# A change to a kernel

A Trainium2 kernel in Tile. Each change is traced through the code before it is run; then its result is given, and at the end why.

## The inputs

From the reference program:

~~~python
D_MODEL = 1024
BATCH = 1
SEQ = 1024
DEPTH = 1
GLA_HEADS = 4
GLA_DK = D_MODEL // 2
GLA_DV = D_MODEL
GLA_HK = GLA_DK // GLA_HEADS
GLA_HV = GLA_DV // GLA_HEADS
GLA_RANK = 16
GLA_TAU = 16.0
GLA_CHUNK = 64
SB_HEADS = 8
SB_WIDTH = D_MODEL
SB_HD = SB_WIDTH // SB_HEADS
SB_BLOCK = 128
N_BRANCH = 2
EPS = 1e-6
SPLIT_SIZES = [GLA_DK, GLA_DK, GLA_DV, GLA_DV, GLA_RANK,
               SB_WIDTH, SB_WIDTH, SB_WIDTH, SB_WIDTH, N_BRANCH * D_MODEL]
SPLIT_IDX = [int(v) for v in np.cumsum(SPLIT_SIZES)[:-1]]
IN_COLS = int(sum(SPLIT_SIZES))
kernel_name = "gla_stickbreaking_gated_hybrid"
_drawn_inputs = setup_inputs
def setup_inputs(seed: int = 0) -> dict:
    key = jax.random.key(seed)
    ks = jax.random.split(key, 12)
    f = jnp.float32
    x = jax.random.normal(ks[0], (BATCH, SEQ, D_MODEL), f)
    norm_g = 1.0 + 0.02 * jax.random.normal(ks[1], (D_MODEL,), f)
    w_in = jax.random.normal(ks[2], (D_MODEL, IN_COLS), f) * D_MODEL ** -0.5
    w_dec_up = jax.random.normal(ks[3], (GLA_RANK, GLA_DK), f) * GLA_RANK ** -0.5
    b_dec = 0.1 * jax.random.normal(ks[4], (GLA_DK,), f)
    gla_norm_g = 1.0 + 0.02 * jax.random.normal(ks[5], (GLA_HV,), f)
    w_pa = jax.random.normal(ks[6], (GLA_DV, D_MODEL), f) * GLA_DV ** -0.5
    w_pb = jax.random.normal(ks[7], (SB_WIDTH, D_MODEL), f) * SB_WIDTH ** -0.5
    b_gate = 0.01 * jax.random.normal(ks[8], (N_BRANCH * D_MODEL,), f)
    w_o = jax.random.normal(ks[9], (D_MODEL, D_MODEL), f) * D_MODEL ** -0.5
    final_g = 1.0 + 0.02 * jax.random.normal(ks[10], (D_MODEL,), f)
    return {"x": x, "norm_g": norm_g, "w_in": w_in, "w_dec_up": w_dec_up, "b_dec": b_dec,
            "gla_norm_g": gla_norm_g, "w_pa": w_pa, "w_pb": w_pb, "b_gate": b_gate,
            "w_o": w_o, "final_g": final_g}
def setup_inputs(seed=0):
    import zlib
    import numpy as np
    out = dict(_drawn_inputs(seed))
    spreads = {}
    factors = {'norm_g': 3.724, 'b_dec': 4.247, 'gla_norm_g': 23.771, 'b_gate': 27.805, 'final_g': 8.518}
    for name, (base, spread) in spreads.items():
        noise = np.random.default_rng([zlib.crc32(name.encode()), seed]).standard_normal(out[name].shape)
        drawn = base * np.exp(spread * noise) if base else spread * noise
        out[name] = __import__('jax').numpy.asarray(drawn.astype(out[name].dtype))
    for name, factor in factors.items():
        out[name] = (out[name] * factor).astype(out[name].dtype)
    return out
~~~

## The kernel

This version passes the check below. Parts that the changes do not touch are left out, as marked.

~~~python
import math
from contextlib import ExitStack
import concourse.bass as bass
import concourse.tile as tile
from concourse import mybir
from concourse._compat import with_exitstack
from concourse.masks import make_identity
F32 = mybir.dt.float32
F32R = mybir.dt.float32r
AF = mybir.ActivationFunctionType
ALU = mybir.AluOpType
PSUM = bass.MemoryType.PSUM
P = 128
T = 1024
D = 1024
KB = D // P
NT = T // P
HALF = 512
EPS = 1e-6
GLA_H = 4
SB_H = 8
DV = 256
CH = 64
NCH = T // CH
TAU = 16.0
RANK = 16
C_GQ, C_GK, C_GV, C_GG, C_GR = 0, 512, 1024, 2048, 3072
C_SQ, C_SK, C_SV, C_SG, C_MA, C_MB = 3088, 4112, 5136, 6160, 7184, 8208
SB_PLAN = [(0, 0), (0, 0), (0, 0), (0, 1), (0, 0), (0, 0), (1, 0), (0, 1)]
BANKS = {"pp": 3, "z": 2}
WARM = (13, 10)
EDGE = 224
SCRATCH = 1024
class Line:
    def __init__(self, items):
        self.items = list(items)
    def run(self, n=None):
        while self.items and (n is None or n > 0 or not self.items[0][1]):
            f, unit = self.items.pop(0)
            f()
            if unit and n is not None:
                n -= 1
class Pairs:
    def __init__(self, jobs):
        self.jobs = [j() for j in jobs]
        self.at = 0
        for j in self.jobs[:2]:
            j["load"]()
        for s in range(3):
            self.jobs[0]["split"][s]()
    def run(self, n=None):
        while self.at < 7 * len(self.jobs) and (n is None or n > 0):
            i, u = divmod(self.at, 7)
            nxt = self.jobs[i + 1] if i + 1 < len(self.jobs) else None
            if u == 0:
                self.jobs[i]["split"][3]()
            elif nxt and u in (2, 4, 6):
                nxt["split"][u // 2 - 1]()
            if u == 1 and i + 2 < len(self.jobs):
                self.jobs[i + 2]["load"]()
            self.jobs[i]["unit"](u)
            self.at += 1
            if n is not None:
                n -= 1
@with_exitstack
def hybrid_layer(ctx: ExitStack, tc: tile.TileContext, x, norm_g, w_in, w_up, b_dec,
                 gla_g, w_pa, w_pb, b_gate, w_o, final_g, out):
    nc = tc.nc
    x2 = x[0]
    o2 = out[0]
    inv_sqrt = 1.0 / math.sqrt(P)
    edge = ctx.enter_context(tc.tile_pool(name="edge", bufs=1, side="right"))
    edge.tile([P, EDGE // 4], F32, tag="edge", name="edge")
    const = ctx.enter_context(tc.tile_pool(name="const", bufs=1))
    dram = ctx.enter_context(tc.tile_pool(name="dram", bufs=1, space=bass.MemoryType.DRAM))
    ps = ctx.enter_context(tc.tile_pool(name="ps", bufs=2, space=PSUM))
    sw = ctx.enter_context(tc.tile_pool(name="sw", bufs=3, reuse_waits="tile"))
    ev = ctx.enter_context(tc.tile_pool(name="ev", bufs=5, reuse_waits="tile"))
    hp = ctx.enter_context(tc.tile_pool(name="hp", bufs=1, side="right", reuse_waits="tile"))
    def dram_set(nm, count, shape, dt=F32):
        return [dram.tile(shape, dt, tag=f"{nm}{i}", name=f"d_{nm}{i}") for i in range(count)]
    d_q, d_k = (dram_set(nm, SB_H, [P, 2, T]) for nm in "qk")
    d_v = dram_set("v", SB_H, [P, NT, 2, P])
    d_sg = dram_set("sg", SB_H, [P, T])
    d_osb = dram_set("osb", SB_H, [P, T])
    d_gq, d_gk, d_e1, d_e2 = (dram_set(nm, GLA_H, [P, T]) for nm in ("gq", "gk", "e1", "e2"))
    d_gv = dram_set("gv", GLA_H, [P, NT, 2, DV])
    d_gg = dram_set("gg", GLA_H, [P, 2, T])
    d_ogl = dram_set("ogl", GLA_H, [P, 2, T])
    d_ga, d_gb, d_ma = (dram_set(nm, KB, [P, T]) for nm in ("ga", "gb", "ma"))
    d_a21 = dram_set("a21", 2, [P, 4, HALF])
    ident = const.tile([P, P], F32, tag="ident", name="ident")
    make_identity(nc, ident)
    warm = ps.tile([P, HALF], F32, tag="av", name="warm", bufs=1)
    def keep_warm(n):
        for _ in range(n):
            nc.tensor.matmul(warm[:, 0:P], ident, ident, start=True, stop=True)
    keep_warm(WARM[0])
    nhalf = const.tile([P, 1], F32, tag="nhalf", name="nhalf")
    nc.gpsimd.memset(nhalf, -0.5)
    vcol = const.tile([P, 22], F32, tag="vcol", name="vcol")
    def load_cols(vrow):
        nc.sync.dma_start(vrow[0:16, :], b_gate.rearrange("(c p) -> c p", p=P))
        nc.sync.dma_start(vrow[16:20, :], b_dec.rearrange("(c p) -> c p", p=P))
        nc.sync.dma_start(vrow[20:22, :], gla_g.rearrange("(c p) -> c p", p=P))
        pt = ps.tile([P, HALF], F32, tag="tr", name="vcol_ps")
        nc.tensor.transpose(pt[:, 0:22], vrow, ident[0:22, 0:22])
        nc.vector.tensor_copy(vcol, pt[:, 0:22])
    def split(src, hi, lo, eng=nc.vector):
        nc.scalar.activation(hi, src, AF.Copy)
        eng.tensor_sub(lo, src, hi.bitcast(F32))
    def half(n):
        return slice(n * HALF, (n + 1) * HALF)
    def raw_tile():
        return sw.tile([P, KB, DV], F32, tag="raw", name="raw", bufs=2)
    def w_tile(s):
        return sw.tile([P, KB, P], F32R, tag="w" + s, name="w" + s)
    def load_w(w, c0, eng=nc.vector):
        raw = raw_tile()[:, :, 0:P]
        nc.sync.dma_start(raw, w[:, c0:c0 + P].rearrange("(k p) c -> p k c", p=P))
        hi, lo = w_tile("h"), w_tile("l")
        split(raw, hi, lo, eng)
        return hi, lo
    def load_w256(w, c0):
        raw = raw_tile()
        nc.sync.dma_start(raw, w[:, c0:c0 + DV].rearrange("(k p) c -> p k c", p=P))
        res = []
        for i in range(2):
            hi, lo = (w_tile(s).rearrange("p k c -> p (k c)").rearrange("p (k c) -> p k c", c=DV) for s in "hl")
            split(raw[:, 4 * i:4 * i + 4], hi, lo)
            res.append((hi, lo))
        return res
    def proj_t(w, quads, n, tag="pp"):
        whi, wlo = w
        pt = ps.tile([P, HALF], F32, tag=tag, name=tag, bufs=BANKS[tag])
        for kb in range(KB):
            q = quads[n, kb % 2]
            h_, l_ = q[0][:, kb // 2], q[1][:, kb // 2]
            nc.tensor.matmul(pt, whi[:, kb], h_, start=kb == 0, stop=False)
            nc.tensor.matmul(pt, whi[:, kb], l_, start=False, stop=False)
            nc.tensor.matmul(pt, wlo[:, kb], h_, start=False, stop=kb == KB - 1)
        return pt
    def proj_n(ws, quads, tb, n=DV):
        pt = ps.tile([P, HALF], F32, tag="pp", name="pp", bufs=3)
        cs = slice(tb % 4 * P, (tb % 4 + 1) * P)
        for kb in range(KB):
            q = quads[tb // 4, kb % 2]
            h_, l_ = q[0][:, kb // 2, cs], q[1][:, kb // 2, cs]
            whi, wlo = ws(kb)
            nc.tensor.matmul(pt[:, 0:n], h_, whi, start=kb == 0, stop=False)
            nc.tensor.matmul(pt[:, 0:n], h_, wlo, start=False, stop=False)
            nc.tensor.matmul(pt[:, 0:n], l_, whi, start=False, stop=kb == KB - 1)
        return pt[:, 0:n]
    def rows_of(ws):
        return lambda kb: (ws[kb // 4][0][:, kb % 4], ws[kb // 4][1][:, kb % 4])
    def rstd_of(ssq, inv_n, r):
        nc.vector.tensor_scalar(r, ssq, inv_n, EPS, op0=ALU.mult, op1=ALU.add)
        nc.gpsimd.tensor_tensor(r, r, nhalf, op=ALU.pow)
    def pair_job(w, c0, evict):
        t = {}
        def load():
            raw = raw_tile()
            nc.sync.dma_start(raw, w[:, c0:c0 + DV].rearrange("(k p) c -> p k c", p=P))
            b = raw.rearrange("p (j two) (e c) -> p two e j c", two=2, c=P)
            tt = sw.tile([P, 4, 4, P], F32, tag="tt", name="tt", bufs=1)
            t2, t1, t3, t4 = (tt[:, i] for i in range(4))
            nc.gpsimd.tensor_sub(t1, b[:, 0, 1], b[:, 0, 0])
            nc.gpsimd.tensor_sub(t2, b[:, 1, 1], t1)
            nc.gpsimd.tensor_sub(t3, b[:, 1, 1], b[:, 0, 1])
            nc.gpsimd.tensor_sub(t4, b[:, 1, 0], t2)
            t["b"], t["tt"] = b, tt
        def two(nm, src):
            hi, lo = (w_tile(s).rearrange("p k c -> p (k c)").rearrange("p (e j c) -> p e j c", e=2, c=P)
                      for s in "hl")
            split(src, hi, lo)
            for e in range(2):
                t[nm[e]] = (hi[:, e], lo[:, e])
        def b22():
            hi, lo = (sw.tile([P, 4, P], F32R, tag="d" + s, name="d" + s, bufs=1) for s in "hl")
            split(t["b"][:, 1, 1], hi, lo)
            t["B22"] = hi, lo
        splits = [lambda: two(("B11", "B21"), t["b"][:, :, 0]), lambda: two(("T2", "T1"), t["tt"][:, 0:2]),
                  b22, lambda: two(("T3", "T4"), t["tt"][:, 2:4])]
        def product(bank, b, a, first=False):
            if first:
                t[bank] = ps.tile([P, HALF], F32, tag="pp", name="pp", bufs=3)
            pt, (bh, bl), (ah, al) = t[bank], t[b], comb[a]
            for j in range(4):
                nc.tensor.matmul(pt, bh[:, j], ah[:, j], start=first and j == 0, stop=False, skip_group_check=True)
                nc.tensor.matmul(pt, bh[:, j], al[:, j], start=False, stop=False, skip_group_check=True)
                nc.tensor.matmul(pt, bl[:, j], ah[:, j], start=False, stop=j == 3, skip_group_check=True)
        def keep(nm, bank):
            t[nm] = ev.tile([P, HALF], F32, tag="f", name="f")
            nc.scalar.activation(t[nm], t[bank], AF.Copy)
        def unit(u):
            if u == 0:
                product("x", "B11", "A11", first=True)
                keep("s1", "x")
            elif u == 1:
                product("y", "B21", "A12", first=True)
                evict(0, 0, t["y"], t["s1"])
            elif u == 2:
                product("x", "T2", "S2")
                keep("s2", "x")
            elif u == 3:
                product("z", "T1", "S1", first=True)
                keep("s5", "z")
            elif u == 4:
                product("x", "T3", "S3")
                evict(1, 1, t["x"], t["s5"])
            elif u == 5:
                product("z", "B22", "S4")
                evict(1, 0, t["z"], t["s2"])
            else:
                product("x", "T4", "A22")
                evict(0, 1, t["x"], None)
        return lambda: {"load": load, "split": splits, "unit": unit}
    def total(bank, add):
        if add is None:
            return bank
        nc.vector.tensor_add(add, bank, add)
        return add
    def stage():
        return ev.tile([P, 2, HALF], F32R, tag="o", name="o", bufs=3)
    def quarter(pool, nm, tag):
        return tuple(pool.tile([P, 4, HALF], F32R, tag=tag + s, name=nm + s, bufs=1) for s in "hl")
    SIDE = {(0, 0): "a11", (0, 1): "a12", (1, 1): "a22"}
    def quads_in(last_pool, nm):
        q = {k: quarter(hp, nm + tag, tag) for k, tag in SIDE.items()}
        q[1, 0] = quarter(last_pool, nm + "a21", "a21")
        return q
    s_ctx = ExitStack()
    sp = s_ctx.enter_context(tc.tile_pool(name="sp", bufs=1, side="right", reuse_waits="tile"))
    SLOTS = ["s2h", "s2l", "s1h", "s1l", "s3h", "s3l", "s4h", "s4l"]
    def slot(i, shape, name, dt=F32):
        n = math.prod(shape[1:])
        return (sp.tile([P, 4, HALF], dt, tag=SLOTS[i], name=name, bufs=1)
                .rearrange("p a b -> p (a b)")[0:shape[0], 0:n])
    a21_ctx = ExitStack()
    a21p = a21_ctx.enter_context(tc.tile_pool(name="a21p", bufs=1, side="right", reuse_waits="tile"))
    hq = quads_in(a21p, "h")
    comb = {"A11": hq[0, 0], "A12": hq[0, 1], "A22": hq[1, 1]}
    rcode = const.tile([P, NT, RANK], F32, tag="rcode", name="rcode")
    VR = DV + RANK
    vst = {}
    def store_v(key, i, tb):
        st = vst.pop((key, tb // 2)) if tb % 2 else None
        if st is not None:
            for e in range(2):
                nc.sync.dma_start(d_v[2 * i + e][:, tb - 1:tb + 1], st[:, :, :, e * P:(e + 1) * P].bitcast(F32))
    def v_stage(key, tb):
        if tb % 2 == 0:
            vst[key, tb // 2] = (stage().rearrange("p a b -> p (a b)")
                                 .rearrange("p (t s c) -> p t s c", t=2, s=2))
        return vst[key, tb // 2][:, tb % 2]
    with tc.tile_pool(name="p0", bufs=3, reuse_waits="tile") as p0:
        gb = p0.tile([P, D], F32, tag="gb", name="gb", bufs=1)
        xts, xpair = {}, {}
        def load_x(tb):
            if tb % 2 == 0:
                xpair[tb // 2] = slot(tb // 2, [P, 2 * D], "xt")
            xts[tb] = xpair[tb // 2][:, tb % 2 * D:(tb % 2 + 1) * D]
            nc.sync.dma_start(xts[tb], x2[tb * P:(tb + 1) * P, :])
        load_x(0)
        nc.sync.dma_start(gb, norm_g.partition_broadcast(P))
        def load_vr(i):
            raw = raw_tile().rearrange("p a b -> p (a b)")[:, 0:4 * VR].rearrange("p (k c) -> p k c", c=VR)
            hi, lo = (slot(4 + 2 * i + s, [P, 4 * VR], "vw", F32R).rearrange("p (k c) -> p k c", c=VR)
                      for s in range(2))
            rows = w_in[4 * i * P:(4 * i + 4) * P, :]
            nc.sync.dma_start(raw[:, :, 0:DV], rows[:, C_SV:C_SV + DV].rearrange("(k p) c -> p k c", p=P))
            nc.sync.dma_start(raw[:, :, DV:VR], rows[:, C_GR:C_GR + RANK].rearrange("(k p) c -> p k c", p=P))
            return raw, hi, lo
        xss, rs = {}, {}
        def norm_a(tb):
            ssq = p0.tile([P, 1], F32, tag="ssq", name="ssq")
            xs = xss[tb] = p0.tile([P, D], F32, tag="xs", name="xs")
            nc.scalar.activation(xs, xts[tb], AF.Square, accum_out=ssq)
            r = rs[tb] = p0.tile([P, 1], F32, tag="r", name="r")
            rstd_of(ssq, 1.0 / D, r)
        def norm_b(tb):
            nc.vector.scalar_tensor_tensor(xss[tb], xts.pop(tb), rs.pop(tb), gb,
                                           op0=ALU.mult, op1=ALU.mult)
        ws0 = [load_vr(0), load_vr(1)]
        for tb in range(1, NT):
            load_x(tb)
        def first_v(tb):
            pt = proj_n(rows_of(ws0), hq, tb, VR)
            st = v_stage(0, tb)
            split(pt[:, 0:DV], st[:, 0], st[:, 1])
            store_v(0, 0, tb)
            nc.vector.tensor_copy(rcode[:, tb], pt[:, DV:VR])
        def turn_x(tb):
            xs = xss.pop(tb).rearrange("p (j two c) -> p two j c", two=2, c=P)
            for g in range(2):
                pt = ps.tile([P, HALF], F32, tag="tr", name="tr")
                for j in range(4):
                    nc.tensor.transpose(pt[:, j * P:(j + 1) * P], xs[:, g, j], ident)
                cs = slice(tb % 4 * P, (tb % 4 + 1) * P)
                q = hq[tb // 4, g]
                split(pt.rearrange("p (a b) -> p a b", a=4), q[0][:, :, cs], q[1][:, :, cs])
# ... lines 302 to 319 left out
        load_cols(p0.tile([22, P], F32, tag="vrow", name="vrow", bufs=1))
    v_ctx = ExitStack()
    vw = v_ctx.enter_context(tc.tile_pool(name="vw", bufs=2, reuse_waits="tile"))
    vws, vraw = {}, {}
    def v_load(c0, key):
        vraw[key] = raw_tile()
        nc.sync.dma_start(vraw[key], w_in[:, c0:c0 + DV].rearrange("(k p) c -> p k c", p=P))
    def v_split(key, i):
        hi, lo = ((vw.tile([P, 4, DV], F32R, tag="v" + s, name="v" + s) if i else
                   w_tile(s).rearrange("p k c -> p (k c)").rearrange("p (k c) -> p k c", c=DV)) for s in "hl")
        split(vraw[key][:, 4 * i:4 * i + 4], hi, lo)
        vws.setdefault(key, []).append((hi, lo))
    def v_unit(key, tb):
        nm, i = key
        st = v_stage(key, tb)
        split(proj_n(rows_of(vws[key]), hq, tb), st[:, 0], st[:, 1])
        if nm == "s":
            store_v(key, i, tb)
        elif tb % 2:
            nc.sync.dma_start(d_gv[i][:, tb - 1:tb + 1], vst.pop((key, tb // 2)).bitcast(F32))
    def ch3(a):
        return a.rearrange("p (c t) -> p c t", t=CH)
    ebl = const.tile([P, GLA_H, NCH], F32, tag="ebl", name="ebl")
# ... lines 343 to 347 left out
        for tb in range(NT):
# ... lines 349 to 353 left out
    st = Line(vline)
# ... lines 355 to 365 left out
    U = [u2[h // 2][:, h % 2 * T:(h % 2 + 1) * T] for h in range(GLA_H)]
    E = [e2[h // 2][:, h % 2 * T:(h % 2 + 1) * T] for h in range(GLA_H)]
    def stack(dst, src, rows):
        for r0, part in zip((0, 32, 64), rows):
            if part == "h":
                nc.scalar.activation(dst[r0:r0 + RANK], src, AF.Copy)
        r0 = 32 * rows.index("l")
        nc.vector.tensor_sub(dst[r0:r0 + RANK], src, dst[0:RANK].bitcast(F32))
    def code(n):
        if n == 0:
            stack(wst, wup, "hlh")
        pt = ps.tile([P, HALF], F32, tag="tr", name="tr")
        for b in range(4):
            nc.tensor.transpose(pt[0:RANK, b * P:(b + 1) * P], rcode[:, n * 4 + b], ident)
        stack(rst[:, half(n)], pt[0:RANK, :], "hhl")
    def logit(h):
        for n in range(2):
            pt = ps.tile([P, HALF], F32, tag="tr", name="tr")
            nc.tensor.matmul(pt, wst[:, h * P:(h + 1) * P], rst[:, half(n)], start=True, stop=True)
            nc.vector.tensor_scalar(U[h][:, half(n)], pt, vcol[:, 16 + h:17 + h], None, op0=ALU.add)
    def decay_a(h):
        nc.vector.scalar_tensor_tensor(E[h], U[h], -1.0, U[h], op0=ALU.mult, op1=ALU.min)
        nc.scalar.activation(E[h], E[h], AF.Exp)
    def decay_b(h):
        nc.scalar.activation(E[h], E[h], AF.Ln, bias=1.0)
        nc.vector.scalar_tensor_tensor(E[h], U[h], 0.0, E[h], op0=ALU.min, op1=ALU.subtract)
    def decay_c(h):
        nc.vector.tensor_tensor_scan(U[h], rmask, E[h], 0.0, op0=ALU.mult, op1=ALU.add)
    def decay_d(h):
        nc.scalar.activation(E[h], U[h], AF.Exp, scale=1.0 / TAU)
        nc.scalar.activation(U[h], U[h], AF.Exp, scale=-1.0 / TAU)
    def decay_e(h):
        nc.vector.tensor_copy(ebl[:, h], ch3(E[h])[:, :, CH - 1])
        nc.sync.dma_start(d_e1[h], E[h])
        nc.sync.dma_start(d_e2[h], U[h])
    f = {}
    def fresh(nm):
        f[nm] = ev.tile([P, HALF], F32, tag="f", name="f")
        return f[nm]
    def whole(nm, q, j):
        return lambda: nc.gpsimd.tensor_add(fresh(nm), q[0][:, j].bitcast(F32), q[1][:, j].bitcast(F32))
    def sum2(nm, a, b, op=ALU.subtract):
        return lambda: nc.gpsimd.tensor_tensor(fresh(nm), f[a], f[b], op=op)
    def part(nm, j):
        def go():
            if nm not in comb:
                comb[nm] = quarter(sp, nm, nm.lower())
            split(f[nm], comb[nm][0][:, j], comb[nm][1][:, j])
        return go
    line = [[] for _ in range(36)]
    for j in range(4):
        ops = [whole("a21", hq[1, 0], j), whole("a22", hq[1, 1], j), sum2("S1", "a21", "a22", ALU.add),
               whole("a11", hq[0, 0], j), sum2("S3", "a11", "a21"), sum2("S2", "S1", "a11"),
               whole("a12", hq[0, 1], j), sum2("S4", "a12", "S2")]
        for i, op in enumerate(ops):
            line[8 * j + i].append(op)
        for i, nm in ((2, "S1"), (4, "S3"), (5, "S2"), (7, "S4")):
            line[8 * j + i + 3].insert(0, part(nm, j))
    manual = ExitStack()
    manual.enter_context(tc.manual_schedule(engines={mybir.EngineType.Activation, mybir.EngineType.DVE}))
    for a in range(2):
        v_split(vjobs[0][0], a)
    st.run(1)
    for i, s in enumerate("hl"):
        nc.sync.dma_start(d_a21[i], hq[1, 0][i].bitcast(F32))
    for fn, hs in ((code, ((0,), (1,))), (logit, ((0, 1), (2, 3))), (decay_a, ((0, 1), (2, 3))),
                   (decay_b, ((0,), (1,), (2,), (3,))), (decay_c, ((0,), (1,), (2,), (3,))),
                   (decay_d, ((0,), (1,), (2,), (3,))), (decay_e, ((0, 1, 2, 3),))):
        for group in hs:
            for h in group:
                fn(h)
            st.run(1)
    for ops in line:
        for op in ops:
            op()
        st.run(1)
    manual.close()
    def qk_pair(c0, i, dst):
        def evict(J, n, bank, add):
            v = total(bank, add)
            o = stage()
            split(v, o[:, 0], o[:, 1])
            nc.sync.dma_start(dst[2 * i + J][:, :, half(n)], o.bitcast(F32))
        return pair_job(w_in, c0 + i * DV, evict)
    def gqk_pair(c0, i, scale, d_e, dst):
        def evict(J, n, bank, add):
            h = 2 * i + J
            e = ev.tile([P, HALF], F32, tag="f", name="f")
            nc.sync.dma_start(e, d_e[h][:, half(n)])
            nc.vector.scalar_tensor_tensor(e, total(bank, add), scale, e, op0=ALU.mult, op1=ALU.mult)
            nc.sync.dma_start(dst[h][:, half(n)], e)
        return pair_job(w_in, c0 + i * DV, evict)
    def silu(v, dst):
        o = stage().bitcast(F32)
        nc.scalar.activation(o[:, 0], v, AF.Sigmoid)
        nc.vector.tensor_mul(o[:, 1], v, o[:, 0])
        nc.sync.dma_start(dst, o[:, 1])
    def gg_pair(h):
        return pair_job(w_in, C_GG + h * DV,
                        lambda J, n, bank, add: silu(total(bank, add), d_gg[h][:, J, half(n)]))
    def merge_pair(c0, i, b0, dst):
        def evict(J, n, bank, add):
            eb = 2 * i + J
            o = stage().bitcast(F32)
            nc.scalar.activation(o[:, 0], total(bank, add), AF.Sigmoid, bias=vcol[:, b0 + eb:b0 + eb + 1])
            nc.sync.dma_start(dst[eb][:, half(n)], o[:, 0])
        return pair_job(w_in, c0 + i * DV, evict)
    def gla_qk(i):
        return [gqk_pair(C_GQ, i, inv_sqrt, d_e1, d_gq), gqk_pair(C_GK, i, 1.0, d_e2, d_gk)]
    st.run()
    v_ctx.close()
    a21_ctx.close()
    pairs = Pairs(gla_qk(0) + [gg_pair(0), merge_pair(C_MA, 0, 0, d_ga), gg_pair(1)] + gla_qk(1) +
                  [gg_pair(2), gg_pair(3)] +
                  [f for i in range(4) for f in (qk_pair(C_SQ, i, d_q), qk_pair(C_SK, i, d_k))] +
                  [merge_pair(C_MA, i, 0, d_ga) for i in range(1, 4)] +
                  [merge_pair(C_MB, i, 8, d_gb) for i in range(4)])
    pairs.run(24)
    gl_ctx = ExitStack()
    gv = gl_ctx.enter_context(tc.tile_pool(name="gv", bufs=2, reuse_waits="tile"))
    tri = gv.tile([P, P], F32, tag="tri", name="tri", bufs=1)
    nc.gpsimd.memset(tri, 1.0)
    nc.gpsimd.affine_select(tri, tri, pattern=[[1, P]], compare_op=ALU.is_ge, fill=0.0,
                            base=0, channel_multiplier=-1)
    am = [gv.tile([P, P], F32, tag=f"am{i}", name=f"am{i}", bufs=1) for i in range(2)]
    for a in am:
        nc.gpsimd.memset(a[CH:P, 0:CH], 0.0)
    gh, ghalf, gblk = {}, {}, {}
    steps = [(h, b) for h in range(GLA_H) for b in range(NT)]
    def split2(src, shape, tag, bufs=2):
        hi = gv.tile(shape, F32R, tag=tag + "h", name=tag + "h", bufs=bufs)
        lo = gv.tile(shape, F32R, tag=tag + "l", name=tag + "l", bufs=bufs)
        split(src, hi, lo)
        return hi, lo
    def gl_head(h):
        ends = ebl[:, h].rearrange("p (b two) -> p b two", two=2)
        fac = gv.tile([P, 3, NT, 2], F32, tag="fac", name="fac")
        nc.vector.memset(fac, 1.0)
        nc.vector.tensor_mul(fac[:, 2, :, 0], ends[:, :, 0], ends[:, :, 1])
        nc.vector.tensor_copy(fac[:, 0, :, 0], fac[:, 2, :, 0])
        nc.vector.tensor_copy(fac[:, 0, :, 1], ends[:, :, 1])
        nc.vector.tensor_copy(fac[:, 1, :, 1], ends[:, :, 0])
        gh[h] = {"fac": fac}
    def gl_half(h, m):
        if m == 0:
            gl_head(h)
        qe, q2, ke = (gv.tile([P, HALF], F32, tag=t, name=t) for t in ("qe", "q2", "ke"))
        nc.sync.dma_start(qe, d_gq[h][:, half(m)])
        nc.sync.dma_start(ke, d_gk[h][:, half(m)])
        nc.gpsimd.tensor_mul(ch3(q2), ch3(qe),
                             gh[h]["fac"][:, 1, 4 * m:4 * m + 4].rearrange("p b two -> p (b two)")
                             .unsqueeze(2).to_broadcast([P, 8, CH]))
        ghalf[h, m] = {"qe": qe, "q2": q2, "ke": ke}
    def gl_load(h, b):
        v = gv.tile([P, 2, DV], F32R, tag="v", name="v", bufs=3)
        nc.sync.dma_start(v.bitcast(F32), d_gv[h][:, b])
        g = gv.tile([P, 2, P], F32, tag="g", name="g", bufs=3)
        nc.sync.dma_start(g, d_gg[h][:, :, b * P:(b + 1) * P])
        gblk[h, b] = {"v": (v[:, 0], v[:, 1]), "g": g}
    def gl_local(h, b):
# ... lines 526 to 529 left out
        pa = ps.tile([P, HALF], F32, tag="z", name="pa")
        nc.tensor.matmul(pa[0:CH, 0:P], q["ke"][:, c:c + CH], q["q2"][:, ts], start=True, stop=True)
        nc.tensor.matmul(pa[CH:P, CH:P], q["ke"][:, c + CH:c + P], q["qe"][:, c + CH:c + P],
                         start=True, stop=True)
        nc.vector.tensor_mul(a[0:CH, 0:CH], pa[0:CH, 0:CH], tri[0:CH, 0:CH])
        nc.vector.tensor_mul(a[:, CH:P], pa[:, CH:P], tri[:, CH:P])
        t["am"] = split2(a, [P, P], "as")
        if b:
            t["qs"] = split2(q["q2"][:, ts], [P, P], "qs")
        if b + 1 < NT:
            k2 = gv.tile([P, 2, CH], F32, tag="k2", name="k2", bufs=1)
            nc.vector.tensor_mul(k2, ch3(q["ke"][:, ts]),
                                 fac[:, 0, b].unsqueeze(2).to_broadcast([P, 2, CH]))
            pt = ps.tile([P, HALF], F32, tag="tr", name="tr")
            nc.tensor.transpose(pt[:, 0:P], k2.rearrange("p two t -> p (two t)"), ident)
            t["kn"] = split2(pt[:, 0:P], [P, P], "kn")
    def mm3(dst, a, b, start=True, stop=True):
        nc.tensor.matmul(dst, a[0], b[0], start=start, stop=False)
        nc.tensor.matmul(dst, a[0], b[1], start=False, stop=False)
        nc.tensor.matmul(dst, a[1], b[0], start=False, stop=stop)
    def gl_out(h, b):
        t, st_ = gblk[h, b], gh[h]
        if b + 1 < NT:
            pu = ps.tile([P, HALF], F32, tag="z", name="pu")
            mm3(pu[:, 0:DV], t["kn"], t["v"])
        po = ps.tile([P, HALF], F32, tag="av", name="po", bufs=1)
# ... lines 556 to 558 left out
        if b == 0:
            S = st_["S"] = gv.tile([P, DV], F32, tag="S", name="S", bufs=1)
            nc.vector.tensor_copy(S, pu[:, 0:DV])
        elif b + 1 < NT:
            S = st_["S"]
            nc.vector.scalar_tensor_tensor(S, S, st_["fac"][:, 2, b, 0:1], pu[:, 0:DV],
                                           op0=ALU.mult, op1=ALU.add)
        if b + 1 < NT:
            st_["Ss"] = split2(S, [P, DV], "Ss", 1)
        on = t["on"] = gv.tile([P, DV], F32, tag="on", name="on", bufs=1)
        ssq = gv.tile([P, 1], F32, tag="ssq", name="ssq")
        nc.scalar.activation(on, po[:, 0:DV], AF.Square, accum_out=ssq)
        r = gv.tile([P, 1], F32, tag="r", name="r")
        rstd_of(ssq, 1.0 / DV, r)
        nc.vector.tensor_scalar(on, po[:, 0:DV], r, None, op0=ALU.mult)
    def gl_gate(h, b):
        t = gblk.pop((h, b))
        pt = ps.tile([P, HALF], F32, tag="tr", name="tr")
        for j in range(2):
            js = slice(j * P, (j + 1) * P)
            nc.tensor.transpose(pt[:, js], t["on"][:, js], ident)
        for j in range(2):
            js = slice(j * P, (j + 1) * P)
            nc.vector.scalar_tensor_tensor(t["g"][:, j], pt[:, js], vcol[:, 20 + j:21 + j], t["g"][:, j],
                                           op0=ALU.mult, op1=ALU.mult)
        nc.sync.dma_start(d_ogl[h][:, :, b * P:(b + 1) * P], t["g"])
# ... lines 585 to 606 left out
    sl = sl_ctx.enter_context(tc.tile_pool(name="sl", bufs=2, reuse_waits="tile"))
    qts, kts, vts = {}, {}, {}
    def load_head(h):
        kts[h] = sl.tile([P, 2, T], F32R, tag="k", name="k")
        nc.sync.dma_start(kts[h].bitcast(F32), d_k[h])
        vts[h] = sl.tile([P, NT, 2, P], F32R, tag="v", name="v")
        nc.sync.dma_start(vts[h].bitcast(F32), d_v[h])
    def load_q(h, i):
        qts[h, i] = sl.tile([P, 2, P], F32R, tag="q", name="q", bufs=3)
        nc.sync.dma_start(qts[h, i].bitcast(F32), d_q[h][:, :, i * P:(i + 1) * P])
# ... lines 617 to 622 left out
    a21b = ctx.enter_context(tc.tile_pool(name="a21b", bufs=1, side="right", reuse_waits="tile"))
    hq[1, 0] = quarter(a21b, "ha21", "a21")
    for i in range(2):
        nc.sync.dma_start(hq[1, 0][i].bitcast(F32), d_a21[i])
    sb = sr_ctx.enter_context(tc.tile_pool(name="sb", bufs=2, side="right", reuse_waits="tile"))
    bets = {}
    ebuf = [sb.tile([P, T + 64], F32, tag=f"eb{i}", name=f"eb{i}", bufs=1) for i in range(2)]
    m1 = sb.tile([P, P], F32, tag="m1", name="m1", bufs=1)
# ... lines 631 to 635 left out
    bets["first"] = sb.tile([P, T], F32, tag="be", name="be")
    abuf = [tuple(sb.tile([P, KB - 2 * i, 2 * P], F32R, tag=f"at{s}{i}", name=f"at{s}{i}", bufs=1)
# ... lines 638 to 641 left out
    def scores(h, i):
        q, k = qts.pop((h, i)), kts[h]
        L = (i + 1) * P
        off = T - L
        om = ebuf[i % 2]
        be = bets.pop("first", None)
        if be is None:
            be = sb.tile([P, T], F32, tag="be", name="be")
        bets[h, i] = be
        npc = 1 if L <= HALF else 2
        w = L // npc
        for pc in reversed(range(npc)):
            zt = ps.tile([P, HALF], F32, tag="z", name="z")
            n = max(w, 2 * P)
            ksl = slice(pc * w, pc * w + n)
            nc.tensor.matmul(zt[:, 0:n], q[:, 0], k[:, 0, ksl], start=True, stop=False)
            nc.tensor.matmul(zt[:, 0:n], q[:, 0], k[:, 1, ksl], start=False, stop=False)
            nc.tensor.matmul(zt[:, 0:n], q[:, 1], k[:, 0, ksl], start=False, stop=True)
            osl = slice(off + pc * w, off + (pc + 1) * w)
            nc.scalar.activation(om[:, osl], zt[:, 0:w], AF.Sigmoid, scale=-inv_sqrt)
            nc.scalar.activation(be[:, osl], zt[:, 0:w], AF.Sigmoid, scale=inv_sqrt)
        dg = om[:, T - P:T][:, ::-1]
        nc.vector.tensor_tensor_scan(dg, dg, m1[:, ::-1], 1.0, op0=ALU.mult, op1=ALU.max)
        if i:
            rest = om[:, off:T - P][:, ::-1]
            nc.vector.tensor_tensor_scan(rest, rest, rest, om[:, T - P:T - P + 1],
                                         op0=ALU.mult, op1=ALU.min)
        nc.gpsimd.affine_select(be[:, T - P:T], be[:, T - P:T], pattern=[[-1, P]],
                                compare_op=ALU.is_gt, fill=0.0, base=0,
                                channel_multiplier=1)
        nc.vector.tensor_mul(be[:, off:T], be[:, off:T], om[:, off + 1:T + 1])
    def turn(h, i):
        be = bets.pop((h, i))
        ath, atl = abuf[(i // 2 + 1) % 2]
        qc = slice((i % 2) * P, (i % 2 + 1) * P)
        s0 = 1 - i % 2
        nb = i + 1
        for b0 in range(0, nb, 4):
            bn = min(4, nb - b0)
            pt = ps.tile([P, HALF], F32, tag="tr", name="tr")
# ... lines 682 to 684 left out
            ss = slice(s0 + b0, s0 + b0 + bn)
            split(pt[:, 0:bn * P].rearrange("p (a b) -> p a b", a=bn),
                  ath[:, ss, qc], atl[:, ss, qc])
    def values(h, m):
        ath, atl = abuf[(m + 1) % 2]
        v = vts[h]
        gs = slice(m * DV, (m + 1) * DV)
        gate = ev.tile([P, HALF], F32, tag="f", name="f")[:, 0:DV]
        nc.sync.dma_start(gate, d_sg[h][:, gs])
        pav = ps.tile([P, HALF], F32, tag="av", name="av", bufs=1)
        ns = 2 * m + 2
        for s in range(ns):
            j = 2 * m + 1 - s
            nc.tensor.matmul(pav[:, 0:DV], v[:, j, 0], ath[:, s], start=s == 0, stop=False)
            nc.tensor.matmul(pav[:, 0:DV], v[:, j, 0], atl[:, s], start=False, stop=False)
            nc.tensor.matmul(pav[:, 0:DV], v[:, j, 1], ath[:, s], start=False, stop=s == ns - 1)
        nc.vector.tensor_mul(gate, pav[:, 0:DV], gate)
        nc.sync.dma_start(d_osb[h][:, gs], gate)
    raws = {}
    def reload_dma(srcs, key, ns=(0, 1)):
        raw = raws[key] = raw_tile().rearrange("p a b -> p (a b)")[:, 0:2 * len(ns) * HALF].rearrange(
            "p (e t) -> p e t", e=2)
        for e, s in enumerate(srcs):
            nc.sync.dma_start(raw[:, e], s[:, ns[0] * HALF:(ns[-1] + 1) * HALF])
    def reload_split(quads, key, j, ns=(0, 1)):
        raw = raws.pop(key)
        for i, n in enumerate(ns):
            for e in range(2):
                q = quads[n, e]
                split(raw[:, e, half(i)], q[0][:, j], q[1][:, j])
    ws = {}
    def load(w, c0, key):
        return (lambda: ws.__setitem__(key, load_w(w, c0)), False)
    def unit(key, quads, n, fn):
        return (lambda: fn(proj_t(ws[key], quads, n)), True)
    def ma_half(pt, eb, n):
        o = stage().bitcast(F32)
        nc.sync.dma_start(o[:, 0], d_ga[eb][:, half(n)])
        nc.vector.tensor_mul(o[:, 1], pt, o[:, 0])
        nc.sync.dma_start(d_ma[eb][:, half(n)], o[:, 1])
    oq = {}
    def gate_load(h):
        return load(w_in, C_SG + h * P, ("g", h))
    def gate(h, n):
        return unit(("g", h), hq, n, lambda pt: silu(pt, d_sg[h][:, half(n)]))
    def pa_load(eb):
        return load(w_pa, eb * P, ("a", eb))
    def pa(eb, n):
        return unit(("a", eb), oq, n, lambda pt: ma_half(pt, eb, n))
    def o_dma(n, j):
        return (lambda: reload_dma((d_ogl[j][:, 0], d_ogl[j][:, 1]), ("o", n, j), (n,)), False)
    def o_split(n, j):
        def go():
            for e in range(2):
                if (n, e) not in oq:
                    nm = f"a{n + 1}{e + 1}"
                    oq[n, e] = quarter(a21b if nm == "a21" else hp, "o" + nm, nm)
            reload_split(oq, ("o", n, j), j, (n,))
        return (go, False)
    line = [gate_load(0), gate_load(1)]
    for h in range(5):
        line += [gate_load(h + 2), gate(h, 0), gate(h, 1)]
    line += [gate(5, 0), gate_load(7), gate(6, 0), o_dma(0, 0), gate(7, 0), o_dma(0, 1), o_split(0, 0), gate(5, 1),
             o_dma(0, 2), o_split(0, 1), o_dma(0, 3), gate(6, 1), o_split(0, 2), pa_load(0), o_split(0, 3), pa_load(1),
             gate(7, 1), o_dma(1, 0), pa_load(2), pa(0, 0), o_dma(1, 1), o_split(1, 0), o_dma(1, 2), pa(1, 0),
             o_split(1, 1), o_dma(1, 3), pa(2, 0), o_split(1, 2), o_split(1, 3)]
    for eb in range(KB):
        line += ([pa(eb, 0)] if eb > 2 else []) + [pa(eb, 1)] + ([pa_load(eb + 3)] if eb + 3 < KB else [])
    st = Line(line)
    st.run(2)
    scores(0, 0)
    for s, (h, i) in enumerate(steps):
        if s + 2 < len(steps):
            load_q(*steps[s + 2])
        if i == 1 and h + 1 < SB_H:
            load_head(h + 1)
        if s + 1 < len(steps):
            scores(*steps[s + 1])
        st.run(SB_PLAN[i][0])
        turn(h, i)
        st.run(SB_PLAN[i][1])
        if i % 2:
            values(h, i // 2)
    sl_ctx.close()
    sr_ctx.close()
    pq = ctx.enter_context(tc.tile_pool(name="pq", bufs=1, reuse_waits="tile"))
    pb_ctx = ExitStack()
    pb = pb_ctx.enter_context(tc.tile_pool(name="pb", bufs=1, side="right", reuse_waits="tile"))
    bq = {k: quarter(pb, "b", f"b{k[0]}{k[1]}") for k in hq}
    def b_dma(j):
        reload_dma((d_osb[2 * j], d_osb[2 * j + 1]), j)
    mq = {}
    def pb_load(eb):
        return load(w_pb, eb * P, ("b", eb))
    def pb_unit(eb, n):
        return unit(("b", eb), bq, n, lambda pt: m_half(pt, eb, n))
    b_dma(0)
    b_dma(1)
    st.run(1)
    reload_split(bq, 0, 0)
    b_dma(2)
    st.run(1)
    reload_split(bq, 1, 1)
    b_dma(3)
    st.run(1)
    reload_split(bq, 2, 2)
    pb_load(0)[0]()
    st.run(1)
    reload_split(bq, 3, 3)
    pb_load(1)[0]()
    st.run()
    mq.update(quads_in(a21b, "m"))
    def m_half(pt, eb, n):
        o = stage().bitcast(F32)
        nc.sync.dma_start(o[:, 0], d_gb[eb][:, half(n)])
        nc.sync.dma_start(o[:, 1], d_ma[eb][:, half(n)])
        nc.vector.tensor_mul(o[:, 0], pt, o[:, 0])
        nc.vector.tensor_add(o[:, 0], o[:, 0], o[:, 1])
        q = mq[n, eb % 2]
        split(o[:, 0], q[0][:, eb // 2], q[1][:, eb // 2])
    line = []
    for eb in range(KB):
        line += ([pb_load(eb + 2)] if eb + 2 < KB else []) + [pb_unit(eb, 0), pb_unit(eb, 1)]
    Line(line).run()
    wsA = rows_of(load_w256(w_o, 0))
    fg = pq.tile([P, D], F32, tag="fg", name="fg", bufs=1)
    nc.sync.dma_start(fg, final_g.partition_broadcast(P))
    xA = pq.tile([P, NT, DV], F32, tag="xA", name="xA", bufs=1)
    nc.sync.dma_start(xA, x2[:, 0:DV].rearrange("(b p) c -> p b c", p=P))
    ssq = pq.tile([P, NT, 3], F32, tag="ssq", name="ssq", bufs=1)
    pb_ctx.close()
    po = ctx.enter_context(tc.tile_pool(name="po", bufs=2, side="right", reuse_waits="tile"))
    wB = [[po.tile([P, D - DV], F32R, tag=f"wo{s}{k}", name=f"wo{s}{k}", bufs=1) for k in range(KB)]
          for s in "hl"]
    ygA = po.tile([P, NT, DV], F32, tag="ygA", name="ygA", bufs=1)
    for kb in range(KB):
        raw = raw_tile().rearrange("p a b -> p (a b)")[:, 0:D - DV]
        nc.sync.dma_start(raw, w_o[kb * P:(kb + 1) * P, DV:D])
        split(raw, wB[0][kb], wB[1][kb])
    def finish(tb, k, c0, pt, y, yg):
        n = y.shape[-1]
        nc.vector.tensor_add(y, pt, y)
        junk = ps.tile([P, HALF], F32, tag="tr", name="junk")
        nc.scalar.activation(junk[:, 0:n], y, AF.Square, accum_out=ssq[:, tb, k:k + 1])
        nc.vector.tensor_mul(yg, y, fg[:, c0:c0 + n])
    for tb in range(NT):
        finish(tb, 0, 0, proj_n(wsA, mq, tb), xA[:, tb], ygA[:, tb])
    for tb in range(NT):
        ts = slice(tb * P, (tb + 1) * P)
        y = po.tile([P, D - DV], F32, tag="y", name="y")
        nc.sync.dma_start(y, x2[ts, DV:D])
        yg = po.tile([P, D], F32, tag="yg", name="yg")
        nc.gpsimd.tensor_copy(yg[:, 0:DV], ygA[:, tb])
        for k, (c0, n) in ((1, (DV, HALF)), (2, (DV + HALF, DV))):
            a = c0 - DV
            pt = proj_n(lambda kb: (wB[0][kb][:, a:a + n], wB[1][kb][:, a:a + n]), mq, tb, n)
            finish(tb, k, c0, pt, y[:, a:a + n], yg[:, c0:c0 + n])
        pre = po.tile([P, 1], F32, tag="pre", name="pre")
        nc.vector.tensor_scalar(pre, ssq[:, tb, 0:1], ssq[:, tb, 1:2], D * EPS, op0=ALU.add, op1=ALU.add)
        r = po.tile([P, 1], F32, tag="r", name="r")
        nc.vector.tensor_scalar(r, ssq[:, tb, 2:3], pre, 1.0 / D, op0=ALU.add, op1=ALU.mult)
        nc.gpsimd.tensor_tensor(r, r, nhalf, op=ALU.pow)
        cut = 640
        nc.vector.tensor_scalar(yg[:, 0:cut], yg[:, 0:cut], r, None, op0=ALU.mult)
        nc.sync.dma_start(o2[ts, 0:cut], yg[:, 0:cut])
        nc.scalar.activation(yg[:, cut:D], yg[:, cut:D], AF.Copy, scale=r)
        nc.scalar.dma_start(o2[ts, cut:D], yg[:, cut:D])
_INS = ["x", "norm_g", "w_in", "w_dec_up", "b_dec", "gla_norm_g", "w_pa", "w_pb", "b_gate",
        "w_o", "final_g"]
def kernel(**inputs):
# ... lines 855 to 859 left out
    for name in _INS:
        a = np.ascontiguousarray(inputs[name])
        arrays[f"in_{name}_dram"] = a
        args.append(nc.dram_tensor(f"in_{name}_dram", a.shape, mybir.dt.from_np(a.dtype),
                                   kind="ExternalInput").ap())
    args.append(nc.dram_tensor("out_0_dram", (1, T, D), F32, kind="ExternalOutput").ap())
# ... lines 866 to 870 left out
~~~

## The check

Each version is built for the chip and then run in the instruction-level simulator with its race detector on. The run must end, and the outputs must be finite and agree with the reference within bounds. A version can fail by a data race, a semaphore race, a deadlock, NaN or inf, wrong values, a read of memory that it has not written, or a refusal by the build. The simulator fills memory that was never written with NaN and refuses most reads of bytes that still belong to an earlier tile. Tile gives a tile its slot at its first write; tiles of one tag take their slots in the order in which the code first writes them, while other ready work may be reordered; a deadlock over slots is found when the kernel is built.

## Change 1, to the kernel above

~~~diff
--- before.py
+++ after.py
@@ -44,8 +44,9 @@
     def __init__(self, jobs):
         self.jobs = [j() for j in jobs]
         self.at = 0
-        for j in self.jobs[:2]:
-            j["load"]()
+    def load(self, i):
+        self.jobs[i]["load"]()
+    def start(self):
         for s in range(3):
             self.jobs[0]["split"][s]()
     def run(self, n=None):
@@ -130,12 +131,15 @@
             split(raw[:, 4 * i:4 * i + 4], hi, lo)
             res.append((hi, lo))
         return res
+    def block(quads, n, kb):
+        if callable(quads):
+            return quads(n, kb)
+        return tuple(a[:, kb // 2] for a in quads[n, kb % 2])
     def proj_t(w, quads, n, tag="pp"):
         whi, wlo = w
         pt = ps.tile([P, HALF], F32, tag=tag, name=tag, bufs=BANKS[tag])
         for kb in range(KB):
-            q = quads[n, kb % 2]
-            h_, l_ = q[0][:, kb // 2], q[1][:, kb // 2]
+            h_, l_ = block(quads, n, kb)
             nc.tensor.matmul(pt, whi[:, kb], h_, start=kb == 0, stop=False)
             nc.tensor.matmul(pt, whi[:, kb], l_, start=False, stop=False)
             nc.tensor.matmul(pt, wlo[:, kb], h_, start=False, stop=kb == KB - 1)
@@ -144,8 +148,7 @@
         pt = ps.tile([P, HALF], F32, tag="pp", name="pp", bufs=3)
         cs = slice(tb % 4 * P, (tb % 4 + 1) * P)
         for kb in range(KB):
-            q = quads[tb // 4, kb % 2]
-            h_, l_ = q[0][:, kb // 2, cs], q[1][:, kb // 2, cs]
+            h_, l_ = (a[:, cs] for a in block(quads, tb // 4, kb))
             whi, wlo = ws(kb)
             nc.tensor.matmul(pt[:, 0:n], h_, whi, start=kb == 0, stop=False)
             nc.tensor.matmul(pt[:, 0:n], h_, wlo, start=False, stop=False)
@@ -156,8 +159,9 @@
     def rstd_of(ssq, inv_n, r):
         nc.vector.tensor_scalar(r, ssq, inv_n, EPS, op0=ALU.mult, op1=ALU.add)
         nc.gpsimd.tensor_tensor(r, r, nhalf, op=ALU.pow)
-    def pair_job(w, c0, evict):
+    def pair_job(w, c0, evict, ops=None, before=None):
         t = {}
+        ops = comb if ops is None else ops
         def load():
             raw = raw_tile()
             nc.sync.dma_start(raw, w[:, c0:c0 + DV].rearrange("(k p) c -> p k c", p=P))
@@ -184,7 +188,7 @@
         def product(bank, b, a, first=False):
             if first:
                 t[bank] = ps.tile([P, HALF], F32, tag="pp", name="pp", bufs=3)
-            pt, (bh, bl), (ah, al) = t[bank], t[b], comb[a]
+            pt, (bh, bl), (ah, al) = t[bank], t[b], ops[a]
             for j in range(4):
                 nc.tensor.matmul(pt, bh[:, j], ah[:, j], start=first and j == 0, stop=False, skip_group_check=True)
                 nc.tensor.matmul(pt, bh[:, j], al[:, j], start=False, stop=False, skip_group_check=True)
@@ -193,6 +197,8 @@
             t[nm] = ev.tile([P, HALF], F32, tag="f", name="f")
             nc.scalar.activation(t[nm], t[bank], AF.Copy)
         def unit(u):
+            if before:
+                before(u)
             if u == 0:
                 product("x", "B11", "A11", first=True)
                 keep("s1", "x")
@@ -480,6 +486,9 @@
                   [f for i in range(4) for f in (qk_pair(C_SQ, i, d_q), qk_pair(C_SK, i, d_k))] +
                   [merge_pair(C_MA, i, 0, d_ga) for i in range(1, 4)] +
                   [merge_pair(C_MB, i, 8, d_gb) for i in range(4)])
+    pairs.load(0)
+    pairs.load(1)
+    pairs.start()
     pairs.run(24)
     gl_ctx = ExitStack()
     gv = gl_ctx.enter_context(tc.tile_pool(name="gv", bufs=2, reuse_waits="tile"))
@@ -748,8 +757,9 @@
              o_dma(0, 2), o_split(0, 1), o_dma(0, 3), gate(6, 1), o_split(0, 2), pa_load(0), o_split(0, 3), pa_load(1),
              gate(7, 1), o_dma(1, 0), pa_load(2), pa(0, 0), o_dma(1, 1), o_split(1, 0), o_dma(1, 2), pa(1, 0),
              o_split(1, 1), o_dma(1, 3), pa(2, 0), o_split(1, 2), o_split(1, 3)]
-    for eb in range(KB):
+    for eb in range(5):
         line += ([pa(eb, 0)] if eb > 2 else []) + [pa(eb, 1)] + ([pa_load(eb + 3)] if eb + 3 < KB else [])
+    line += [pa(eb, n) for n in range(2) for eb in (5, 6, 7)]
     st = Line(line)
     st.run(2)
     scores(0, 0)
@@ -767,52 +777,91 @@
             values(h, i // 2)
     sl_ctx.close()
     sr_ctx.close()
-    pq = ctx.enter_context(tc.tile_pool(name="pq", bufs=1, reuse_waits="tile"))
     pb_ctx = ExitStack()
     pb = pb_ctx.enter_context(tc.tile_pool(name="pb", bufs=1, side="right", reuse_waits="tile"))
-    bq = {k: quarter(pb, "b", f"b{k[0]}{k[1]}") for k in hq}
+    bop = {nm: quarter(pb, "b" + nm, "b" + nm) for nm in ("A11", "A22", "S1", "S3", "S4")}
+    braw, bf = {}, {}
     def b_dma(j):
-        reload_dma((d_osb[2 * j], d_osb[2 * j + 1]), j)
-    mq = {}
-    def pb_load(eb):
-        return load(w_pb, eb * P, ("b", eb))
-    def pb_unit(eb, n):
-        return unit(("b", eb), bq, n, lambda pt: m_half(pt, eb, n))
+        braw[j] = raw_tile().rearrange("p a b -> p (a b)").rearrange("p (e n t) -> p n e t", e=2, n=2)
+        for e in range(2):
+            nc.sync.dma_start(braw[j][:, :, e], d_osb[2 * j + e].rearrange("p (n t) -> p n t", n=2))
+    def b_sums(j):
+        a = braw[j]
+        for nm, x1, x2_, op in (("S1", a[:, 1, 0], a[:, 1, 1], ALU.add), ("S3", a[:, 0, 0], a[:, 1, 0], ALU.subtract),
+                                ("S2", "S1", a[:, 0, 0], ALU.subtract), ("S4", a[:, 0, 1], "S2", ALU.subtract)):
+            x1, x2_ = (bf[j, v] if isinstance(v, str) else v for v in (x1, x2_))
+            bf[j, nm] = ev.tile([P, HALF], F32, tag="f", name="f")
+            nc.gpsimd.tensor_tensor(bf[j, nm], x1, x2_, op=op)
+    def b_parts(j, nms):
+        a = braw[j]
+        for nm in nms:
+            src = {"A11": a[:, 0, 0], "A12": a[:, 0, 1], "A22": a[:, 1, 1]}.get(nm)
+            split(bf[j, nm] if src is None else src, bop[nm][0][:, j], bop[nm][1][:, j])
+    M, pre = {}, {}
+    PLACE = {0: (a21b, "a21"), 1: (hp, "a22"), 2: (hp, "a11"), 3: (hp, "a12")}
+    d_m = dram.tile([P, 2, 4, HALF], F32, tag="dm", name="d_m")
+    def m_tile(j):
+        if j not in M:
+            M[j] = quarter(PLACE[j][0], f"m{j}", PLACE[j][1])
+        return M[j]
+    def m_pair(i):
+        def before(u):
+            if i == 3 and u == 3:
+                for s in range(2):
+                    nc.sync.dma_start(m_tile(2)[s].bitcast(F32), d_m[:, s])
+            if u in (0, 2, 3, 4):
+                J, n = {0: (0, 0), 2: (1, 1), 3: (1, 0), 4: (0, 1)}[u]
+                o = pre[J, n] = stage().bitcast(F32)
+                nc.sync.dma_start(o[:, 0], d_gb[2 * i + J][:, half(n)])
+                nc.sync.dma_start(o[:, 1], d_ma[2 * i + J][:, half(n)])
+        def evict(J, n, bank, add):
+            o = pre.pop((J, n))
+            nc.vector.tensor_mul(o[:, 0], total(bank, add), o[:, 0])
+            nc.gpsimd.tensor_add(o[:, 0], o[:, 0], o[:, 1])
+            if i == 2:
+                m = stage()
+                split(o[:, 0], m[:, 0], m[:, 1])
+                nc.sync.dma_start(d_m[:, :, 2 * n + J], m.bitcast(F32))
+            else:
+                hi, lo = m_tile(i)
+                split(o[:, 0], hi[:, 2 * n + J], lo[:, 2 * n + J])
+        return pair_job(w_pb, i * DV, evict, bop, before)
+    pairs = Pairs([m_pair(i) for i in range(4)])
+    early = ("A11", "A22", "S1", "S3", "S4")
     b_dma(0)
     b_dma(1)
+    b_sums(0)
     st.run(1)
-    reload_split(bq, 0, 0)
-    b_dma(2)
+    b_parts(0, early)
+    b_sums(1)
     st.run(1)
-    reload_split(bq, 1, 1)
-    b_dma(3)
+    b_parts(1, early)
     st.run(1)
-    reload_split(bq, 2, 2)
-    pb_load(0)[0]()
+    bop["S2"], bop["A12"] = quarter(hp, "bS2", "a11"), quarter(hp, "bA12", "a12")
+    for j in range(2):
+        b_parts(j, ("A12", "S2"))
+        b_dma(j + 2)
+    b_sums(2)
     st.run(1)
-    reload_split(bq, 3, 3)
-    pb_load(1)[0]()
+    b_parts(2, ("A12", "S2") + early)
+    pairs.load(0)
+    b_sums(3)
+    st.run(1)
+    pairs.start()
+    b_parts(3, ("A11", "A12", "S2", "S1", "S3", "S4", "A22"))
+    pairs.load(1)
     st.run()
-    mq.update(quads_in(a21b, "m"))
-    def m_half(pt, eb, n):
-        o = stage().bitcast(F32)
-        nc.sync.dma_start(o[:, 0], d_gb[eb][:, half(n)])
-        nc.sync.dma_start(o[:, 1], d_ma[eb][:, half(n)])
-        nc.vector.tensor_mul(o[:, 0], pt, o[:, 0])
-        nc.vector.tensor_add(o[:, 0], o[:, 0], o[:, 1])
-        q = mq[n, eb % 2]
-        split(o[:, 0], q[0][:, eb // 2], q[1][:, eb // 2])
-    line = []
-    for eb in range(KB):
-        line += ([pb_load(eb + 2)] if eb + 2 < KB else []) + [pb_unit(eb, 0), pb_unit(eb, 1)]
-    Line(line).run()
+    pairs.run(7 * 3 + 4)
     wsA = rows_of(load_w256(w_o, 0))
+    pairs.run()
+    mq = lambda n, kb: tuple(a[:, 2 * n + kb % 2] for a in M[kb // 2])
+    pb_ctx.close()
+    pq = ctx.enter_context(tc.tile_pool(name="pq", bufs=1, reuse_waits="tile"))
     fg = pq.tile([P, D], F32, tag="fg", name="fg", bufs=1)
     nc.sync.dma_start(fg, final_g.partition_broadcast(P))
     xA = pq.tile([P, NT, DV], F32, tag="xA", name="xA", bufs=1)
     nc.sync.dma_start(xA, x2[:, 0:DV].rearrange("(b p) c -> p b c", p=P))
     ssq = pq.tile([P, NT, 3], F32, tag="ssq", name="ssq", bufs=1)
-    pb_ctx.close()
     po = ctx.enter_context(tc.tile_pool(name="po", bufs=2, side="right", reuse_waits="tile"))
     wB = [[po.tile([P, D - DV], F32R, tag=f"wo{s}{k}", name=f"wo{s}{k}", bufs=1) for k in range(KB)]
           for s in "hl"]
~~~

### Trace

1. The diff in order.
   - `Pairs.__init__` loses its loads and splits, which become `load(i)` and `start()`.
   - `block` lets `quads` be a callable in `proj_t` and `proj_n`.
   - `pair_job` gains `ops` and `before`; `before(u)` runs first in `unit`.
   - The first `pairs` calls `load(0)`, `load(1)`, `start()` before `run(24)`.
   - The `pa` units for eb 5..7 are reordered to all n=0, then all n=1.
   - The pb phase is rewritten as four pair jobs: `bop` quarters (pool `pb`, then hp tags `a11`, `a12`), sums in tag `f` (5 slots), `braw` in tag `raw` (2 slots), staging in tag `o` (3 slots), a DRAM tile `d_m`, and `M` in `a21`, `a22`, `a11`, `a12`.
   - `pq` opens after `pb_ctx.close()`; `mq` becomes a lambda.

2. First `Pairs`. The old order was load 0, load 1, splits 0..2, run. The new calls give the same order at the same place, so nothing differs.

3. `block`. For a dict it returns `a[:, kb // 2]` of `quads[n, kb % 2]`, the same operands as before; `proj_n` then takes `[:, cs]`. For the lambda it returns `a[:, 2 * n + kb % 2]` of `M[kb // 2]`, which is [P, 512]. `evict` writes `hi[:, 2 * n + J]` for block eb = 2i+J, so the indices match.

4. Which units remain after the stick-breaking loop? `SB_PLAN` gives 3 units per head: 24 in all, plus `st.run(2)`, makes 26. The list holds 16 gates, pa(0..2,0), pa(0..2,1), pa(3,·) and pa(4,·): 16+3+3+4 = 26. `run` goes on through non-units, so `pa_load(7)` has run too. The six left are pa(5,0), pa(6,0), pa(7,0), pa(5,1), pa(6,1), pa(7,1). The three `st.run(1)` calls before `quarter(hp, "bS2", "a11")` are therefore exactly the n=0 ones, the last readers of `oq[0,0]` and `oq[0,1]`. Tags `a11` and `a12` can be released.

5. Weight slots (`wh`/`wl`, 3). Weights 5, 6, 7 are live. `pairs.start()` comes after pa(6,1) and takes the slots of 5 and 6; split 2 uses `dh`/`dl`. `split[3]` at u=0 takes the slot of 7, after `st.run()` has issued pa(7,1). `load_w256` comes after 25 units, that is, job 3 units 0..3. It takes the slots of B11/B21 (last read u=1) and T2/T1 (last read u=3). Order closes this.

6. `raw` slots. b0 and b1 fill both. `b_dma(2)` follows b0's last reader, `b_parts(0, ("A12", "S2"))`; `b_dma(3)` likewise for b1. `load(0)` follows `b_parts(2, …)`, and `load(1)` follows `b_parts(3, …)`. No cycle there.

7. `f` slots. `b_sums(0)` takes 4; S2 of j=0 outlives `b_parts(0, early)`. `b_sums(1)` takes 4 more: 5 live. Should a new sum be made to await S2(0)'s slot, that tile's reader depends only on pa(7,0) and not on the waiting sum. It resolves.

8. Sums. `braw` is viewed as p, n, e, t, so `a[:, n, e]` is the quarter (n, e). S1 = a21+a22, S3 = a11−a21, S2 = S1−a11, S4 = a12−S2, identical to the first phase. All seven names that `product` asks for are in `bop` before job 0 unit 0. The gpsimd operands are SBUF F32.

9. `M` slots. M[0] in `a21` and M[1] in `a22` are first written in jobs 0 and 1, after pa(7,1). M[3] in `a12` is first written by job 3's u=1 evict, after that unit's `A12` product, the last. M[2] in `a11` is written by DMA in `before(3)` of job 3, after u=2, the last `S2` product. `d_m` has been filled by job 2's four evicts by then.

10. Space. The right side now holds hp 48 KiB, a21b 16 and `pb` 10 × 8 = 80: 144 KiB beside `sw`, `ev`, `const`. The earlier v phase held hp 48, sp 64, a21p 16 and `vw` 16, also 144. The peak does not grow by these pools.

11. `o` slots: `stage()` has `bufs=3`. `before(u)` allocates at u = 0, 2, 3, 4 for (0,0), (1,1), (1,0), (0,1); the evicts come at u = 1, 4, 5, 6. For jobs 0, 1 and 3:
    - u=0: oA; u=1: oA is consumed.
    - u=2: oB. u=3: oC. u=4: `before(4)` takes oD, then the evict of (1,1) consumes oB.
    - Three live at most: oB, oC, oD. That fits.

12. Job 2 has one more allocation, `m = stage()`, inside `if i == 2`. Do 3 slots suffice?
    - u=0: oA. u=1: evict(0,0) takes m1, splits oA into it and sends it to `d_m`. Two live, then both are released.
    - u=2: oB. u=3: oC. u=4: `if before: before(u)` stands first in `unit`, so oD is written by its DMA before the product. All three slots are held by oB, oC, oD.
    - Still u=4: `evict(1, 1, t["x"], t["s5"])` pops oB, multiplies and adds in place, then `m = stage()` and `split(o[:, 0], m[:, 0], m[:, 1])`. m2 is the fourth tile.

13. Can any of the three be released before m2's first write?
    - oB: its last readers are the two instructions of that `split`, and the first of them is m2's first write. oB waits for m2.
    - oC: last read by the split of evict(1,0) at u=5, which writes m3, a later tile of the same tag. First writes go in code order, so m3 follows m2.
    - oD: last read by the split into m4 at u=6, again behind m2.
    
    Each holder's release needs m2 or a tile behind it, and m2 needs a holder's release.

14. Can reordering rescue it? That would need m2 to be first written before oD. The code writes oD first (the DMA from `d_gb` in `before(4)`), and tiles of one tag keep that order. oD's DMA lacks only a slot, which oA or m1 gave back. No other ready work frees an `o` slot: `ma_half` has finished its tiles by then. The cycle is closed.

15. Remaining places: `pre` is later rebound to a tile, after all pair units have run. `pq` opening later only moves its allocations. The unseen lines of `gl_local`, `gl_out`, `turn` and `kernel` do not bear on tag `o` in job 2.

16. Weighing: values, space and the other tags come out consistent. The single fault is tag `o` in job 2, unit 4: four tiles wanted at once from three slots, where the fourth is needed to free any of them. It holds on every schedule that keeps the tag order. The forecast is a slot deadlock, found when the kernel is built.

Verdict before the run: it deadlocks (chance of passing: 4 in 100).

### Result

The version deadlocked.

~~~text
DeadlockException: Deadlock detected!
Tile o_11381 (needed by I-11382, InstActivation from kernel.py::111) is waiting for a slot of tag 'o' (without tag= or offset=, a tile's tag is its name) of pool 'ev' (bufs=3); all of that tag's slots are held by o_11324, o_11341, o_11363.
Tile pp_11689 (needed by I-11690, InstMatmult from kernel.py::153) is waiting for a slot of tag 'pp' (without tag= or offset=, a tile's tag is its name) of pool 'ps' (bufs=3); all of that tag's slots are held by pp_11433, pp_11631, pp_11660.
Tile y_12005 (needed by I-12006, InstDMACopy from kernel.py::884) is waiting for a slot of tag 'y' (without tag= or offset=, a tile's tag is its name) of pool 'po' (bufs=2); all of that tag's slots are held by y_11863, y_11934.
If the tiles on a line above must be live at the same time, raise bufs= for their tag or give some of them another tag.
  line 915, in kernel: with tile.TileContext(nc) as tc:
~~~

## Trying a fix

Steps 12 and 13 found this: o_11381 is m2, whose first write is I-11382; o_11324, o_11341 and o_11363 are oB, oC and oD. The pp and y lines are likely followers. The repair tried here keeps oD out until m2 is written.

~~~diff
--- before.py
+++ after.py
@@ -810,6 +810,6 @@
                 for s in range(2):
                     nc.sync.dma_start(m_tile(2)[s].bitcast(F32), d_m[:, s])
-            if u in (0, 2, 3, 4):
-                J, n = {0: (0, 0), 2: (1, 1), 3: (1, 0), 4: (0, 1)}[u]
+            if u in (0, 2, 3, 5):
+                J, n = {0: (0, 0), 2: (1, 1), 3: (1, 0), 5: (0, 1)}[u]
                 o = pre[J, n] = stage().bitcast(F32)
                 nc.sync.dma_start(o[:, 0], d_gb[2 * i + J][:, half(n)])
~~~

In job 2, unit 4 now holds oB, oC and m2. At unit 5 oD takes a slot that oB or m2 frees, and m3 joins oC and oD: three. Unit 6 needs only oD and m4. The (0, 1) tile is still loaded before its evict at unit 6. Space does not change. The remaining risk is a fault after unit 4 that the deadlock hid, such as one in reusing `a11` for M[2]. Chance of passing: 91 in 100.

The patched version passed the check.

The run confirms that moving the (0, 1) prefetch from unit 4 to unit 5 removes the cycle, and that no hidden fault of the checked kinds was left behind it; the patched version was not run on a chip. The patch cures the fault. It gives up one unit of lead for that prefetch in all four jobs, though only job 2 needed it. `bufs=` in `stage()` is another place, but the 4 KiB a partition for a fourth slot would first have to be freed elsewhere.

## Why change 1 failed

The rule is a count: a tag cannot hold more live tiles than its `bufs`, and a newcomer cannot wait for a holder whose last reader is itself the newcomer's first write or is held behind it by data or by the order of first writes. It comes from `bufs=3` in `stage()` together with the stated order of first writes. Before the change, `m_half` staged one `o` tile per unit and split straight into `mq`, so no consumer took a second tile of the tag.

On a chip. The build stops while the instructions are being ordered, so no program exists and nothing reaches a chip.

The trace in hindsight. Steps 11 to 14 decided it, and they hold.

Recounted: 2 + 24 = 26 units before the pb phase, six `pa` units left, and 48 + 16 + 80 = 144 KiB against 48 + 64 + 16 + 16 = 144.

The patched version leaves the `f`, `raw` and weight slots and the `a11`/`a12`/`a21`/`a22` reuse of steps 5 to 9 untouched, so its pass settles those doubts for the checker. The trace named no second fault, and none showed. Step 15 sets aside the left-out lines, and the verdict does not rest on them.

To carry over. When a change prefetches tiles ahead of their consumers and one branch of the consumer takes another tile of the same tag, count the live tiles at that unit for that branch against `bufs`. Then check whether any holder can be released without the new tile being written first.
